# A change to a kernel

A Trainium2 kernel in raw Bass. Each change is traced through the code before it is run; then its result is given, and at the end why.

## The inputs

From the reference program:

~~~python
D_MODEL = 1024
BATCH = 1
SEQ = 1024
DEPTH = 1
DEC_BATCH = 8
DEC_SEQ = 16
PAST_LEN = 256
CHUNK = 64
EPS = 1e-6
NEG_INF = -1e30
N_HEADS_A = 8
N_KV_A = 2
GROUP_A = N_HEADS_A // N_KV_A
HEAD_DIM_A = 64
WINDOW = 128
WIN_CHUNKS = WINDOW // CHUNK
BAND = (WIN_CHUNKS + 1) * CHUNK
N_HEADS_B = 4
DK_B = 128
DV_B = 256
Q_A = N_HEADS_A * HEAD_DIM_A
KV_A = N_KV_A * HEAD_DIM_A
Q_B = N_HEADS_B * DK_B
V_B = N_HEADS_B * DV_B
D_IN = Q_A + 2 * KV_A + 2 * Q_B + 2 * V_B + 2 * D_MODEL
SPLITS = (Q_A,
          Q_A + KV_A,
          Q_A + 2 * KV_A,
          Q_A + 2 * KV_A + Q_B,
          Q_A + 2 * KV_A + 2 * Q_B,
          Q_A + 2 * KV_A + 2 * Q_B + V_B,
          Q_A + 2 * KV_A + 2 * Q_B + 2 * V_B)
N_KEYS = 128
N_EXPERTS = N_KEYS * N_KEYS
PEER_HEADS = 8
PEER_QDIM = 256
PEER_HALF = PEER_QDIM // 2
PEER_TOPK = 16
PEER_BLOCK = 128
kernel_name = 'streaming_swa_retention_peer_step'
_drawn_inputs = setup_inputs
def setup_inputs(seed: int = 0) -> dict:
    key = jax.random.key(seed)
    ks = jax.random.split(key, 20)
    f32 = jnp.float32
    def nrm(k, shape, scale):
        return jax.random.normal(k, shape, f32) * scale
    return {
        'x_prompt': nrm(ks[0], (BATCH, SEQ, D_MODEL), 1.0),
        'x_sample': nrm(ks[1], (DEC_BATCH, DEC_SEQ, D_MODEL), 1.0),
        'cache_swa_k': nrm(ks[2], (DEPTH, DEC_BATCH, WINDOW, N_KV_A, HEAD_DIM_A), 1.0),
        'cache_swa_v': nrm(ks[3], (DEPTH, DEC_BATCH, WINDOW, N_KV_A, HEAD_DIM_A), 1.0),
        'state_ret': nrm(ks[4], (DEPTH, DEC_BATCH, N_HEADS_B, DK_B, DV_B), 0.5),
        'norm_mix': 1.0 + nrm(ks[5], (DEPTH, D_MODEL), 0.01),
        'w_in': nrm(ks[6], (DEPTH, D_MODEL, D_IN), D_MODEL ** -0.5),
        'b_gate': nrm(ks[7], (DEPTH, 2 * D_MODEL), 0.02),
        'attn_sinks': nrm(ks[8], (DEPTH, N_HEADS_A), 0.5),
        'w_branch_a': nrm(ks[9], (DEPTH, Q_A, D_MODEL), Q_A ** -0.5),
        'w_branch_b': nrm(ks[10], (DEPTH, V_B, D_MODEL), V_B ** -0.5),
        'w_out': nrm(ks[11], (DEPTH, D_MODEL, D_MODEL), D_MODEL ** -0.5),
        'norm_ffn': 1.0 + nrm(ks[12], (DEPTH, D_MODEL), 0.01),
        'peer_w_q': nrm(ks[13], (DEPTH, D_MODEL, PEER_HEADS * PEER_QDIM), D_MODEL ** -0.5),
        'peer_sub_k1': nrm(ks[14], (DEPTH, N_KEYS, PEER_HALF), PEER_HALF ** -0.5),
        'peer_sub_k2': nrm(ks[15], (DEPTH, N_KEYS, PEER_HALF), PEER_HALF ** -0.5),
        'peer_u': nrm(ks[16], (DEPTH, N_EXPERTS, D_MODEL), D_MODEL ** -0.5),
        'peer_v': nrm(ks[17], (DEPTH, N_EXPERTS, D_MODEL), PEER_HEADS ** -0.5),
        'norm_final': 1.0 + nrm(ks[18], (D_MODEL,), 0.01),
    }
def setup_inputs(seed=0):
    import zlib
    import numpy as np
    out = dict(_drawn_inputs(seed))
    spreads = {}
    factors = {'norm_mix': 3.317,
     'b_gate': 5.9,
     'attn_sinks': 33.064,
     'norm_ffn': 12.088,
     'norm_final': 33.398}
    for name, (base, spread) in spreads.items():
        noise = np.random.default_rng([zlib.crc32(name.encode()), seed]).standard_normal(out[name].shape)
        drawn = base * np.exp(spread * noise) if base else spread * noise
        out[name] = jnp.asarray(drawn.astype(out[name].dtype))
    for name, factor in factors.items():
        out[name] = (out[name] * factor).astype(out[name].dtype)
    return out
~~~

## The kernel

This version passes the check below. Parts that the changes do not touch are left out, as marked.

~~~python
import math
from contextlib import ExitStack
import concourse.bass as bass
import numpy as np
from concourse import mybir
P = 128
D = 1024
KT = D // P
SEQ, DEC_B, DEC_S = 1024, 8, 16
NB = 1 + SEQ // P
CHUNK, WINDOW, EPS, NEG = 64, 128, 1e-6, -1e30
HA, KV, GRP, HD = 8, 2, 4, 64
HB, DK, DV = 4, 128, 256
QA, KA, VA, QB, KB, VB, RG, GA, GB, D_IN = (0, 512, 640, 768, 1280, 1792, 2816, 3840, 4864, 5888)
WT = 16
WC = D_IN // WT
NKEY, PH, TOPK = 128, 8, 16
# ... lines 18 to 24 stand in the diff
f32 = mybir.dt.float32
u32 = mybir.dt.uint32
ALU = mybir.AluOpType
ACT = mybir.ActivationFunctionType
AX = mybir.AxisListType
def shape_tables():
# ... lines 31 to 36 left out
    row = np.arange(P)
    ks = np.arange(WINDOW + DEC_S)[None, :]
    alibi_s = -slopes[row // DEC_S][:, None] * np.abs(WINDOW + (row % DEC_S)[:, None] - ks)
# ... lines 40 to 55 left out
class Steps:
    def __init__(self, eng, sem, base=0):
        self.eng, self.sem, self.base, self.n = eng, sem, base, 0
    def did(self, ins):
        ins.then_inc(self.sem, 1)
        self.n += 1
    def settle(self):
        self.eng.wait_ge(self.sem, self.base + self.n)
DVE_B = 2
# ... lines 65 to 67 left out
STEPS_B = STEPS_C + 2 * DVE_C
STEPS_P = STEPS_B + (NB - 2) * DVE_B
def trunk_kernel(nc, t, o):
    V, S, G, T = nc.vector, nc.scalar, nc.gpsimd, nc.tensor
    ctx = ExitStack()
    with ctx:
        def sb(stack, name, shape, dt=f32):
            return stack.enter_context(nc.sbuf_tensor(name, shape, dt))
        def sem(name):
            return ctx.enter_context(nc.semaphore(name))
        def dram(name, shape, dt=f32):
            return nc.dram_tensor(name, shape, dt, kind="Internal").ap()
        z_d = dram("z_d", (NB * P, D_IN))
        x1_d = dram("x1_d", (NB * P, D))
        h2_d = dram("h2_d", (NB * P, D))
# ... lines 83 to 88 stand in the diff
        def bank(b, n=1):
            return ps[:, b:b + n, :].rearrange("p b n -> p (b n)")
        def rows(ap, blk):
            return ap[bass.ds(blk * P, P), :] if not isinstance(blk, int) else ap[blk * P:(blk + 1) * P, :]
        s_xt, s_x, s_g, s_kv = sem("s_xt"), sem("s_x"), sem("s_g"), sem("s_kv")
        s_w = [sem(f"s_w{i}") for i in range(2)]
        s_ssq, s_ms, s_sq, s_rstd, s_xg = sem("s_ssq"), sem("s_ms"), sem("s_sq"), sem("s_rstd"), sem("s_xg")
        s_mm, s_zact = sem("s_mm"), sem("s_zact")
        s_zst = [sem(f"s_zst{i}") for i in range(2)]
        s_pool, s_z1 = sem("s_pool"), sem("s_z1")
# ... lines 99 to 103 left out
        with ExitStack() as a:
# ... lines 105 to 108 left out
            ssq = sb(a, "ssq", [P, NB])
            junk = sb(a, "junk", [P, 2, D])
            with nc.Block() as block:
                @block.sync
                def _(sp):
# ... lines 114 to 123 left out
                    for q in range(4):
                        sp.wait_ge(s_zact, 2 * (WT // 4) * (q + 1))
                        cols = slice(q * (WT // 4) * WC, (q + 1) * (WT // 4) * WC)
# ... lines 127 to 129 left out
                def _(act):
# ... lines 131 to 138 left out
                    for n in range(WT):
                        for b in range(2):
                            m = 2 * n + b
                            act.wait_ge(s_mm, m + 1)
                            S.activation((Z1 if b else Z)[:, n * WC:(n + 1) * WC], ps[:, m % AB, 0:WC], ACT.Copy, scale=rstd[:, b:b + 1]).then_inc(s_zact, 1)
                @block.vector
                def _(v):
# ... lines 146 to 150 left out
                    V.tensor_scalar(ssq[:], ssq[:], 1.0 / D, EPS, ALU.mult, ALU.add).then_inc(s_ms, 1)
# ... lines 152 to 154 left out
                def _(pe):
                    pe.wait_ge(s_xg, KT)
                    for n in range(WT):
# ... lines 158 to 168 left out
        names = ("z1 z1b zq z2 xld t1 qkv scores sm_s sm_m sm_mx sm_neg sm_d es exp den rden prob pt ptc oat "
                 "oatc st atm ro rok kvp stn stats var rs rstd yn silu ysil yt ytc ga gates ya mixa "
                 "mixb mix mixt mixtc wo x1 ssq2 ms2 sq2 r2 h2 x1st h2st keep kdec").split()
        s = {n: sem("b_" + n) for n in names}
        s_bw, s_bt, s_cache, s_stl, s_sto = sem("b_weights"), sem("b_tables"), sem("b_cache"), sem("b_state_in"), sem("b_state_out")
# ... lines 174 to 184 stand in the diff
                ("Pr", [HA, 2 * P]),
                ("PT", [HA, 2, P]),
# ... lines 187 to 189 left out
        with first as b_:
# ... lines 191 to 212 left out
            def load_mixers(sp, blk, half):
                sp.dma_start(mixers[half], rows(z_d[:, 0:RG], blk)).then_inc(s["z1b" if half else "z1"], 16)
# ... lines 215 to 340 left out
                V.tensor_tensor(X[:], X[:], bank(6, 2), ALU.add).then_inc(s["x1"], 1)
# ... lines 342 to 348 left out
            with nc.Block() as block:
# ... lines 350 to 454 left out
                def _(v):
# ... lines 456 to 464 left out
                    diag = bass.AP(tensor=qm[:].tensor, offset=qm[:].offset,
# ... lines 466 to 553 left out
        def dve_block(v, blk, half, merge):
# ... lines 555 to 560 left out
            q.then_inc(s["kdec"], 1)
            step.did(V.tensor_copy(va[:, 1], z(VA, P, half)))
            v.wait_ge(s["t1"], blk + 1)
# ... lines 564 to 570 stand in the diff
            V.scalar_tensor_tensor(Pr[:, :, 0:P], sc[:, :, 0:P], HD ** -0.5, alibi_c[:] if blk == 1 else alibi[:, :, 0:P], ALU.mult, ALU.add).then_inc(s["sm_s"], 1)
            v.wait_ge(s["st"], blk + 1)
# ... lines 573 to 594 stand in the diff
            for h in range(HB):
                q = V.scalar_tensor_tensor(st[:, h, :], st[:, h, :], math.exp(P * LOG_DECAY[h]),
                                           ps[:, 4 + h // 2, (h % 2) * DV:(h % 2 + 1) * DV], ALU.mult, ALU.add)
# ... lines 598 to 602 left out
        def z(lo, n, half=0):
            if lo < VB:
                return zqk[:, lo:lo + n]
            return zv[:, half, lo - VB:lo - VB + n] if lo < RG else gates[:, lo - RG:lo - RG + n]
        def load_keys_part(sp, blk):
            sp.dma_start(zqk[:], rows(z_d[:, 0:VB], blk)).then_inc(s["zq"], 16)
        def load_values_part(sp, blk):
            sp.dma_start(zv[:, blk % 2], rows(z_d[:, VB:RG], blk)).then_inc(s[HALF[blk % 2]], 16)
# ... lines 611 to 613 left out
        def load_gates(sp, blk):
            sp.dma_start(gates[:], rows(z_d[:, RG:], blk)).then_inc(s["z2"], 16)
# ... lines 616 to 641 left out
        IXD1 = sb(mid, "IXD1", [P, NK], u32)
        GD1 = sb(mid, "GD1", [P, NK])
        with ExitStack() as b_:
# ... lines 645 to 648 left out
            def dve_point(v, blk, j):
                pass
            with nc.Block() as block:
# ... lines 652 to 663 left out
                def _(g):
                    g.wait_ge(s_wb, 16 * 5)
                    g.sem_inc(s_pool, 1)
# ... lines 667 to 684 left out
                def _(v):
# ... lines 686 to 691 left out
                    dve_gate(v, 1)
                    dve_merge(v, 1)
                    dve_residual(v, 1)
# ... lines 695 to 705 stand in the diff
                ("VV", [16, TOPK], f32), ("II", [16, TOPK], u32), ("IF", [16, TOPK], f32), ("CA", [PH, TOPK * TOPK], f32),
                ("BV", [PH, TOPK], f32), ("BP", [PH, TOPK], u32), ("AU", [2, NK], u32), ("AF", [2, NK], f32),
                ("I12", [2, NK], f32), ("IX", [NK], u32), ("GT", [PH, TOPK], f32), ("GS", [PH], f32), ("IXD", [NK], u32),
                ("GD", [NK], f32), ("DOT", [NK], f32), ("GE", [NK], f32), ("WG", [NK], f32), ("nf", [D], f32), ("m4", [4], f32))]
        def load_search(sp):
            sp.dma_start(kt[:, 0], t["sub_k1t"]).then_inc(s_cw, 16)
            sp.dma_start(kt[:, 1], t["sub_k2t"]).then_inc(s_cw, 16)
            sp.dma_start(io[:], t["iota16"]).then_inc(s_cw, 16)
            for k in range(KT):
                sp.dma_start(wq[:, k], t["peer_w_q"][k * P:(k + 1) * P, :]).then_inc(s_cw, 16)
# ... lines 716 to 739 left out
        def act_keys_second(act, blk):
# ... lines 741 to 746 left out
            S.activation((SC1 if blk else SC)[:].rearrange("p k n -> p (k n)"), bank(4, 4), ACT.Copy).then_inc(c["v1"], 1)
# ... lines 748 to 750 left out
        def act_gelu(act, blk, grp):
            act.wait_ge(d["act"], PH * blk + grp + 1)
            cols = slice(grp * UG, (grp + 1) * UG)
            S.activation(GE[:, cols], DOT[:, cols], ACT.Gelu_apprx_tanh).then_inc(d["gelu"], 1)
        def act_norm(act, blk):
            act.wait_ge(d["y"], blk + 1)
# ... lines 757 to 767 stand in the diff
                if (kind, n % UG) == ("u", 0) and grp == PH - 1:
                    g.wait_ge(d["ixl"], blk + 1)
# ... lines 770 to 776 stand in the diff
        def dve_maxima(vals, src, lo, n, step):
            for i in range(n):
                q = V.max(vals[:, i, lo:lo + 8], src[:, i, :])
            step.did(q)
        def dve_places(pos, vals, src, lo, n):
            for i in range(n):
                q = V.max_index(pos[:, i, lo:lo + 8], vals[:, i, lo:lo + 8], src[:, i, :])
# ... lines 784 to 789 left out
        def dve_keys(part, v, blk, step):
# ... lines 791 to 794 left out
            elif part == 5:
                v.wait_ge(c["scc"], blk + 2)
# ... lines 797 to 845 left out
            elif part == 19:
                v.wait_ge(c["ge"], blk + 1)
                V.tensor_reduce(GS[:], GT[:], op=ALU.add, axis=AX.X).then_inc(c["gsum"], 1)
# ... lines 849 to 851 left out
                V.tensor_tensor(GT[:], GT[:], GS[:].unsqueeze(2).to_broadcast([P, PH, TOPK]), ALU.mult).then_inc(c["gate"], 1)
        def dve_hand_over(v, blk):
            v.wait_ge(c["gate"], blk + 1)
            V.tensor_copy((GD1 if blk else GD)[:], GT[:].rearrange("p h k -> p (h k)")).then_inc(d["gtc"], 1)
        def dve_hand_over_places(v, blk):
            v.wait_ge(c["idx"], blk + 1)
            V.tensor_copy(IXD[:, 0:NK - UG], IX[:, 0:NK - UG]).then_inc(d["ixd"], 1)
        def dve_hand_over_last_places(v):
            V.tensor_copy(IXD[:, NK - UG:], IX[:, NK - UG:]).then_inc(d["ixl"], 1)
        FIRST_PART = 7
        def dve_experts(v, blk, more):
            if more:
                step = Steps(v, s_vstep, STEPS_C + DVE_C * (blk + 1))
            v.wait_ge(s_h2, 16)
            v.wait_ge(d["gtc"], blk + 2)
            for n in range(2 * NK):
                kind, grp = ORDER[n // UG]
                k = grp * UG + n % UG
                if more and n % (UG // 2) == 0:
                    part = n // (UG // 2) - FIRST_PART
                    if 0 <= part < PARTS:
                        dve_keys(part, v, blk + 1, step)
                if kind == "v" and n % UG == 0:
                    cols = slice(grp * UG, (grp + 1) * UG)
                    v.wait_ge(d["gelu"], PH * blk + grp + 1)
                    V.tensor_tensor(WG[:, cols], GE[:, cols], GD[:, cols], ALU.mult).then_inc(d["wgt"], 1)
                    v.wait_ge(d["wgt"], PH * blk + grp + 1)
                    if more and grp == PH - 1:
# ... lines 880 to 886 stand in the diff
                    V.tensor_tensor_reduce(out=row, in0=row, in1=H2[:], scale=1.0, scalar=0.0, op0=ALU.mult,
                                           op1=ALU.add, accum_out=DOT[:, k:k + 1]).then_inc(d["freed"], 1)
                    if n % UG == UG - 1:
                        v.wait_ge(d["freed"], 2 * NK * blk + RING + n + 1)
                        v.sem_inc(d["act"], 1)
                elif k < 2:
                    V.tensor_scalar(ACC[:, k], row, WG[:, k:k + 1], None, ALU.mult).then_inc(d["freed"], 1)
                else:
                    v.wait_ge(d["freed"], 2 * NK * blk + RING + n - 1)
                    V.scalar_tensor_tensor(ACC[:, k % 2], row, WG[:, k:k + 1], ACC[:, k % 2], ALU.mult, ALU.add).then_inc(d["freed"], 1)
            v.wait_ge(d["freed"], 2 * NK * blk + RING + 2 * NK)
            V.tensor_tensor(ACC[:, 0], ACC[:, 0], ACC[:, 1], ALU.add).then_inc(d["accz"], 1)
# ... lines 899 to 910 stand in the diff
                wq = sb(q_, "wq_s", [P, KT, PH * 256])
                Q = sb(q_, "Q_s", [P, 16, P])
                qT = sb(q_, "qT_s", [P, 16, P])
            ring = sb(m, "ring_s", [P, RING, D])
            ACC = sb(m, "ACC_s", [P, 2, D])
# ... lines 916 to 929 stand in the diff
                    sp.dma_start(H[:], rows(h2_d, 0)).then_inc(c["hld"], 16)
                    load_search(sp)
# ... lines 932 to 935 left out
                    sp.dma_start(nf[:], t["norm_final"].to_broadcast([P, D])).then_inc(d["nf"], 16)
                    sp.wait_ge(c["ht"], 1)
                    sp.dma_start(H[:], rows(h2_d, 1)).then_inc(c["hld"], 16)
                    sp.wait_ge(c["v1"], 3)
# ... lines 940 to 948 stand in the diff
                @block.tensor
                def _(pe):
                    pe.wait_ge(s_cw, 16 * (KT + 3))
# ... lines 952 to 955 left out
                    for tile in range(WT):
                        pe.wait_ge(s_w[tile % 2], 16 * (WT // 4) + 16 * (tile // 2) + 16)
                        for b in range(PB):
                            n = tile * PB + b
                            pe.wait_ge(s_zact, 2 * WT + n + 1)
# ... lines 961 to 965 left out
                def _(act):
                    act.sem_inc(c["v1"], 1)
                    act.sem_inc(s_zact, AB)
# ... lines 969 to 971 left out
                    for n in range(WT * PB):
                        if n == GATES_AT:
                            act_gates(act, 0)
                        if n == GATES1_AT:
# ... lines 976 to 981 stand in the diff
                        act.wait_ge(s_mm, 2 * WT + n + 1)
                        S.activation(zo[:, tile % 2, b, :], ps[:, n % AB, 0:WC], ACT.Copy, scale=rstd[:, b + 2:b + 3]).then_inc(s_zact, 1)
# ... lines 984 to 989 stand in the diff
                @block.vector
                def _(v):
                    v.sem_inc(c["scc"], 1)
                    v.sem_inc(d["gtc"], 1)
                    v.sem_inc(d["freed"], RING)
# ... lines 995 to 997 left out
                    v.wait_ge(s_cw, 16 * (KT + 3))
                    v.wait_ge(d["nf"], 16)
# ... lines 1000 to 1002 left out
                    assert step.n == DVE_C, step.n
                    dve_hand_over(v, 0)
# ... lines 1005 to 1010 stand in the diff
                    g.sem_inc(d["pool"], 1)
# ... lines 1012 to 1024 stand in the diff
            PT, HO = over(Pr, yT)
            ru = sb(b_, "ru", [P, PG, D])
            rv = sb(b_, "rv", [P, PG, D])
            AC1 = sb(b_, "AC1", [P, D])
# ... lines 1029 to 1039 stand in the diff
                    v.wait_ge(s_ring[8 + k % PG], BASE_R + 16 * (k // PG + 1))
# ... lines 1041 to 1063 stand in the diff
                S.activation(GE1[:, set_columns(i)], DOT1[:, set_columns(i)], ACT.Gelu_apprx_tanh).then_inc(d["gelu"], 1)
            def pool_values(g, grp):
                if grp:
                    g.wait_ge(d["accz"], BASE_V + grp * PG)
# ... lines 1068 to 1082 stand in the diff
                    load_keys_part(sp, 2)
# ... lines 1084 to 1089 stand in the diff
                    for src, dst in ((KA, o["kp"]), (VA, o["vp"])):
                        sp.dma_start(dst, z_d[(NB - 1) * P:, src:src + P]).then_inc(s_copy, 16)
                    for blk in range(2, NB):
# ... lines 1093 to 1098 left out
                        if blk > 2:
                            sp.wait_ge(s["mixt"], blk)
                            load_gates(sp, blk)
                            sp.wait_ge(s["x1"], blk)
                            sp.dma_start(rows(x1_d, blk - 1), X[:]).then_inc(s["x1st"], 16)
                            sp.wait_ge(s["h2"], blk)
                            sp.dma_start(rows(h2_d, blk - 1), HO[:]).then_inc(s["h2st"], 16)
                            sp.wait_ge(s["x1st"], 16 * blk)
# ... lines 1107 to 1113 stand in the diff
                    sp.dma_start(rows(x1_d, NB - 1), X[:]).then_inc(s["x1st"], 16)
                    sp.wait_ge(s["h2"], NB)
                    sp.dma_start(rows(h2_d, NB - 1), HO[:]).then_inc(s["h2st"], 16)
                    sp.wait_ge(d["yo"], 2)
                    sp.dma_start(rows(o["y"], 1), ru[:, 2]).then_inc(d["yst"], 16)
                    sp.wait_ge(s["x1st"], 16 * NB)
                    sp.wait_ge(s["h2st"], 16 * NB)
                    sp.wait_ge(d["yst"], 16 * 2)
                    sp.wait_ge(s_sto, 16 * HB + 16)
                    sp.wait_ge(s_copy, 16 * 6)
# ... lines 1124 to 1137 stand in the diff
                    pe_block(pe, 2, 0, False)
                    pe.wait_ge(s_wb, 16 * 8)
                    for blk in range(3, NB):
# ... lines 1141 to 1146 left out
                def _(act):
# ... lines 1148 to 1156 left out
                    S.activation(ru[:, 2], AC1[:], ACT.Square, accum_out=m41[:, 0:1]).then_inc(d["ssq"], 1)
                    act.wait_ge(d["ms"], 2)
                    S.activation(m41[:, 2:3], m41[:, 1:2], ACT.Sqrt).then_inc(d["sq"], 1)
# ... lines 1160 to 1177 stand in the diff
                    V.tensor_scalar(m41[:, 1:2], m41[:, 0:1], 1.0 / D, EPS, ALU.mult, ALU.add).then_inc(d["ms"], 1)
                    v.wait_ge(d["sq"], 2)
                    V.reciprocal(m41[:, 3:4], m41[:, 2:3]).then_inc(d["r"], 1)
                    v.wait_ge(d["r"], 2)
                    v.wait_ge(d["nf"], 32)
                    V.scalar_tensor_tensor(ru[:, 2], AC1[:], m41[:, 3:4], ru[:, 1], ALU.mult, ALU.mult).then_inc(d["yo"], 1)
        mid.close()
        RS = 8
        GK = 2
        GR, DR = 8, 4
        e = {n: c[n] for n in "hld ht htc q qc qt qtc sc v1 scc hcp".split()}
        e |= {n: d[n] for n in "gelu gtc ixd ixl y ssq ms sq r yo yst x1 nf".split()}
# ... lines 1190 to 1198 stand in the diff
        with ExitStack() as m:
            kt, io, H, hT, SC, VV, II, IF, CA, BV, BP, AU, AF, I12, IX, GT, GS, IXD, GD, DOT, GE, WG, nf, m4 = search_buffers(m, "_p")
            wq = sb(m, "wq", [P, KT, PH * 256])
            Q = sb(m, "Q", [P, 16, P])
            qT = sb(m, "qT", [P, 16, P])
            ring = sb(m, "ring", [P, RS, 2 * D])
# ... lines 1205 to 1208 left out
            gdi = sb(m, "gdi", [P, GR, P])
# ... lines 1210 to 1282 left out
            def act_diagonals(act, blk, g):
                cols = slice(g * GK, (g + 1) * GK)
# ... lines 1285 to 1398 left out
                V.tensor_copy(IXD[:, 0:NK - UG], IX[:, 0:NK - UG]).then_inc(e["ixd"], 1)
            def dve_hand_last(v, blk):
                V.tensor_copy(IXD[:, NK - UG:], IX[:, NK - UG:]).then_inc(e["ixl"], 1)
# ... lines 1402 to 1404 left out
                V.tensor_copy(GD[:], GT[:].rearrange("p h k -> p (h k)")).then_inc(e["gtc"], 1)
# ... lines 1406 to 1411 left out
                V.tensor_scalar(m4[:, 1:2], m4[:, 0:1], 1.0 / D, EPS, ALU.mult, ALU.add).then_inc(e["ms"], 1)
# ... lines 1413 to 1416 left out
                V.scalar_tensor_tensor(X1[:], ACC[:], m4[:, 3:4], nf[:], ALU.mult, ALU.mult).then_inc(e["yo"], 1)
            def dve_values(v, blk, before, more):
                if more is not None:
                    step = Steps(v, s_vstep, BEFORE["step"] + DVE_P * (more - 1))
                v.wait_ge(e["hcp"], BEFORE["hcp"] + blk)
                for k in range(NK):
                    row = ring[:, k % RS, 0:D]
# ... lines 1424 to 1443 left out
            with nc.Block() as block:
# ... lines 1445 to 1487 left out
                def _(act):
# ... lines 1489 to 1492 left out
                    with act.Fori(FB + 1, NB - 2) as blk:
# ... lines 1494 to 1499 left out
                def _(v):
                    v.sem_inc(e["diag"], GR)
                    v.wait_ge(s_cw, 32 * (KT + 3))
                    v.wait_ge(e["nf"], BEFORE["nf"] + 16)
                    step = Steps(v, s_vstep, STEPS_P)
# ... lines 1505 to 1510 left out
                    with v.Fori(FB + 1, NB - 2) as blk:
# ... lines 1512 to 1514 left out
                    dve_sum(v, NB - 1)
                    dve_mean(v, NB - 1)
# ... lines 1517 to 1524 stand in the diff
                        for n in range(NK):
                            if n % GK == 0:
                                g.wait_ge(e["free"], BEFORE["free"] + NK * (blk - 1) + n + GK - RS)
                                g.sem_inc(d["pool"], 1)
                            if n == NK - UG:
                                g.wait_ge(e["ixl"], BEFORE["ixl"] + blk)
                                g.sem_inc(d["pool"], 1)
                            g.indirect_dma_start(ring[:, n % RS, :], None, uv_d,
                                                 bass.IndirectOffsetOnAxis(ap=IXD[:, n:n + 1], axis=0)).then_inc(s_ring[n % RS], 16)
def kernel(**inputs):
# ... lines 1535 to 1542 left out
    a = {
        "x": x, "x_t": x.T,
        "w_in": w_in.reshape(KT, P, WT, WC).transpose(2, 1, 0, 3).reshape(WT * P, KT * WC),
# ... lines 1546 to 1571 left out
~~~

## The check

Each version is built for the chip and then run in the instruction-level simulator with its race detector on. The run must end, and the outputs must be finite and agree with the reference within bounds. A version can fail by a data race, a semaphore race, a deadlock, NaN or inf, wrong values, a read of memory that it has not written, or a refusal by the build. The simulator fills memory that was never written with NaN and refuses most reads of bytes that still belong to an earlier tile.

## Change 1, to the kernel above

~~~diff
--- before.py
+++ after.py
@@ -18,7 +18,8 @@
 NEXP = NKEY * NKEY
 NK = PH * TOPK
 EARLY = 1
-TABLE_BS, TABLE_E, TABLE_CS = 44, 88, 128
+TABLE_BS, TABLE_E, TABLE_S, TABLE_CS = 22, 40, 60, 72
+AHEAD = 48
 RING = 16
 LOW = -3.0e38
 LOG_DECAY = [math.log1p(-(2.0 ** (-5.0 - h))) for h in range(HB)]
@@ -83,6 +84,7 @@
         idx_d = dram("idx_d", (NB * P, NK), u32)
         gate_d = dram("gate_d", (NB * P, NK))
         uv_d = dram("uv_d", (NEXP, 2 * D))
+        ac_d = dram("ac_d", (P, D))
         ps = ctx.enter_context(nc.psum_tensor("ps", [P, 8, 512], f32))
         ident = sb(ctx, "ident", [P, P])
         s_const = sem("s_const")
@@ -174,11 +176,14 @@
         s_copy, s_samp, s_wb, s_fin = sem("b_cache_copy"), sem("b_sample_tables"), sem("b_wb_wo"), sem("b_final_rows")
         s_zero, s_qm, s_kdm, s_sread, s_supd, s_smm = sem("b_zero"), sem("b_qm"), sem("b_kdm"), sem("b_sread"), sem("b_supd"), sem("b_smm")
         s_vstep, s_qbd, s_tab = sem("b_dve_step"), sem("b_qbd"), sem("b_prompt_tables")
-        s_uv = sem("b_uv_table")
+        s_uv = [sem(f"b_uv_table{i}") for i in range(2)]
         def pool_table(g, lo, hi):
-            with g.Fori(lo, hi) as part:
-                g.dma_start(uv_d[bass.ds(part * P, P), 0:D], rows(t["peer_u"], part)).then_inc(s_uv, 16)
-                g.dma_start(uv_d[bass.ds(part * P, P), D:], rows(t["peer_v"], part)).then_inc(s_uv, 16)
+            for part in range(lo, hi):
+                if part >= 2:
+                    g.wait_ge(s_uv[part % 2], 32 * (part // 2))
+                    g.sem_inc(s_pool, 1)
+                g.dma_start(uv_d[part * P:(part + 1) * P, 0:D], rows(t["peer_u"], part)).then_inc(s_uv[part % 2], 16)
+                g.dma_start(uv_d[part * P:(part + 1) * P, D:], rows(t["peer_v"], part)).then_inc(s_uv[part % 2], 16)
         def block_buffers(b_, tag):
             return [sb(b_, n + tag, [P] + shape) for n, shape in (
                 ("X", [D]),
@@ -564,7 +569,6 @@
             V.tensor_tensor(qdT[:].rearrange("p h n -> p (h n)"), bank(1), into[:].rearrange("p h n -> p (h n)"), ALU.mult)
             V.tensor_copy(qbT[:].rearrange("p h n -> p (h n)"), bank(1))
             V.tensor_copy(kaT[:, 1], ps[:, 3, 0:P]).then_inc(s["qkv"], 1)
-            dve_point(v, blk, 0)
             v.wait_ge(s["scores"], blk + 1)
             sc = ps[:, 0:4, :].rearrange("p b (h n) -> p (b h) n", h=2)
             V.scalar_tensor_tensor(Pr[:, :, P:], sc[:, :, P:], HD ** -0.5, alibi[:, :, P:], ALU.mult, ALU.add)
@@ -573,22 +577,19 @@
             V.tensor_tensor(atm[:].rearrange("p h n -> p (h n)"), bank(6), intra[:].rearrange("p h n -> p (h n)"), ALU.mult).then_inc(s["atm"], 1)
             dve_softmax(v, blk, 2 * P, sink[:], step)
             dve_probs(v, blk, 2 * P)
+            dve_point(v, blk, 0)
             dve_point(v, blk, 1)
-            dve_point(v, blk, 2)
             if merge:
                 dve_merge(v, blk - 1)
             v.wait_ge(s["pt"], blk + 1)
             V.tensor_copy(PT[:, 4:8].rearrange("p h c n -> p (h c n)"), bank(2, 2)).then_inc(s["ptc"], 1)
-            dve_point(v, blk, 3)
+            dve_point(v, blk, 2)
             v.wait_ge(s["oat"], blk + 1)
             V.tensor_copy(oaT[:].rearrange("p j n -> p (j n)"), bank(0)).then_inc(s["oatc"], 1)
             V.tensor_copy(kaT[:, 0], kaT[:, 1])
             V.tensor_copy(va[:, 0], va[:, 1]).then_inc(s["keep"], 1)
             dve_retention_norm(v, blk, 2, step)
-            dve_point(v, blk, 4)
-            dve_point(v, blk, 5)
-            if blk == NB - 1:
-                dve_point(v, blk, 6)
+            dve_point(v, blk, 3)
             if merge:
                 dve_residual(v, blk - 1)
             v.wait_ge(s["kvp"], blk)
@@ -695,11 +696,12 @@
                     dve_norm2(v, 1)
         c = {n: sem("c_" + n) for n in "hld ht hcp htc q qc qt qtc sc scc v1 cand b2 ab abf idxf idx gd ge gsum gr gate".split()}
         d = {n: sem("d_" + n) for n in "x1 nf freed gelu act wgt accz y ssq ms sq r yo yst ixl ixd pool gtc".split()}
-        s_cw, s_cgate, s_h2 = sem("c_weights"), sem("c_carry"), sem("c_h2")
+        s_cw, s_cgate, s_h2, s_ac = sem("c_weights"), sem("c_carry"), sem("c_h2"), sem("c_ahead")
         s_ring = [sem(f"d_ring{i}") for i in range(RING)]
         UG = NK // PH
         ORDER = [("u", 0)] + [x for g in range(1, PH) for x in (("u", g), ("v", g - 1))] + [("v", PH - 1)]
-        USES = 2 * NK // RING
+        ORDER1 = [("u", 0), ("u", 1), ("v", 0), ("u", 2), ("v", 1), ("v", 2)]
+        USES, USES1 = 2 * NK // RING, 2 * AHEAD // RING
         def search_buffers(stack, tag):
             return [sb(stack, n + tag, [P] + shape, dt) for n, shape, dt in (
                 ("kt", [2, NKEY], f32), ("io", [TOPK], f32), ("H", [D], f32), ("hT", [KT, P], f32), ("SC", [16, NKEY], f32),
@@ -757,11 +759,11 @@
             S.activation(ACC[:, 1], ACC[:, 0], ACT.Square, accum_out=m4[:, 0:1]).then_inc(d["ssq"], 1)
             act.wait_ge(d["ms"], blk + 1)
             S.activation(m4[:, 2:3], m4[:, 1:2], ACT.Sqrt).then_inc(d["sq"], 1)
-        def pool_gathers(g, blk):
+        def pool_gathers(g, blk, order, index):
             g.wait_ge(d["ixd"], blk + 1)
             g.sem_inc(d["pool"], 1)
-            for n in range(2 * NK):
-                kind, grp = ORDER[n // UG]
+            for n in range(len(order) * UG):
+                kind, grp = order[n // UG]
                 if n % 4 == 0:
                     g.wait_ge(d["freed"], 2 * NK * blk + n + 4)
                     g.sem_inc(d["pool"], 1)
@@ -770,7 +772,7 @@
                     g.sem_inc(d["pool"], 1)
                 k = grp * UG + n % UG
                 gather = g.indirect_dma_start(ring[:, n % RING, :], None, t["peer_u"] if kind == "u" else t["peer_v"],
-                                              bass.IndirectOffsetOnAxis(ap=IXD[:, k:k + 1], axis=0))
+                                              bass.IndirectOffsetOnAxis(ap=index[:, k:k + 1], axis=0))
                 gather.then_inc(s_ring[n % RING], 16)
         def carry(v):
             v.sem_inc(s_cgate, 1)
@@ -880,7 +882,7 @@
                         dve_hand_over(v, blk + 1)
                 if more and n == 2 * NK - UG // 2:
                     v.wait_ge(c["idx"], blk + 2)
-                    V.tensor_copy(IXD1[:], IX[:])
+                    V.tensor_copy(IXD1[:], IX[:]).then_inc(d["ixd"], 1)
                 row = ring[:, n % RING, :]
                 v.wait_ge(s_ring[n % RING], USES * 16 * blk + 16 * (n // RING + 1))
                 if kind == "u":
@@ -899,12 +901,38 @@
             v.wait_ge(d["accz"], blk + 1)
             v.wait_ge(d["x1"], 16 * blk + 16)
             V.tensor_tensor(ACC[:, 0], ACC[:, 0], X1[:], ALU.add).then_inc(d["y"], 1)
+        def dve_norm(v, blk):
             v.wait_ge(d["ssq"], blk + 1)
             V.tensor_scalar(m4[:, 1:2], m4[:, 0:1], 1.0 / D, EPS, ALU.mult, ALU.add).then_inc(d["ms"], 1)
             v.wait_ge(d["sq"], blk + 1)
             V.reciprocal(m4[:, 3:4], m4[:, 2:3]).then_inc(d["r"], 1)
             v.wait_ge(d["r"], blk + 1)
             V.scalar_tensor_tensor(X1[:], ACC[:, 0], m4[:, 3:4], nf[:], ALU.mult, ALU.mult).then_inc(d["yo"], 1)
+        def dve_experts_ahead(v):
+            v.wait_ge(s_h2, 32)
+            v.wait_ge(d["gtc"], 3)
+            base = 2 * NK + RING
+            for n in range(2 * AHEAD):
+                kind, grp = ORDER1[n // UG]
+                k = grp * UG + n % UG
+                if kind == "v" and n % UG == 0:
+                    cols = slice(grp * UG, (grp + 1) * UG)
+                    v.wait_ge(d["gelu"], PH + grp + 1)
+                    V.tensor_tensor(WG[:, cols], GE[:, cols], GD1[:, cols], ALU.mult).then_inc(d["wgt"], 1)
+                    v.wait_ge(d["wgt"], PH + grp + 1)
+                row = ring[:, n % RING, :]
+                v.wait_ge(s_ring[n % RING], USES * 16 + 16 * (n // RING + 1))
+                if kind == "u":
+                    V.tensor_tensor_reduce(out=row, in0=row, in1=H2A, scale=1.0, scalar=0.0, op0=ALU.mult,
+                                           op1=ALU.add, accum_out=DOT[:, k:k + 1]).then_inc(d["freed"], 1)
+                    if n % UG == UG - 1:
+                        v.wait_ge(d["freed"], base + n + 1)
+                        v.sem_inc(d["act"], 1)
+                elif k == 0:
+                    V.tensor_scalar(ACCA, row, WG[:, k:k + 1], None, ALU.mult).then_inc(d["freed"], 1)
+                else:
+                    v.wait_ge(d["freed"], base + n)
+                    V.scalar_tensor_tensor(ACCA, row, WG[:, k:k + 1], ACCA, ALU.mult, ALU.add).then_inc(d["freed"], 1)
         with ExitStack() as m:
             kt, io, H, hT, SC, VV, II, IF, CA, BV, BP, AU, AF, I12, IX, GT, GS, IXD, GD, DOT, GE, WG, nf, m4 = search_buffers(m, "_s")
             with ExitStack() as q_:
@@ -916,14 +944,15 @@
             X1 = sb(m, "X1_s", [P, D])
             H2 = sb(m, "H2_s", [P, D])
             SC1 = sb(m, "SC1_s", [P, 16, NKEY])
+            H2A, ACCA = [SC1[:, 8 * i:8 * i + 8, :].rearrange("p k n -> p (k n)") for i in range(2)]
             PB = NB - 2
             xg = sb(m, "xg", [P, KT, PB * P])
             w = sb(m, "w", [P, 2, KT, WC])
             zo = sb(m, "zo", [P, 2, PB, WC])
             z_t = z_d[2 * P:, :].rearrange("(b p) c -> p b c", p=P)
-            GATES_AT, GATES1_AT = 12, 70
+            GATES_AT, GATES1_AT = 4, 56
             def gelu_at(n):
-                return (n - 16) // 12 if 16 <= n < 16 + 12 * PH and (n - 16) % 12 == 0 else None
+                return (n - 11) // 11 if 11 <= n < 11 + 11 * PH and (n - 11) % 11 == 0 else None
             with nc.Block() as block:
                 @block.sync
                 def _(sp):
@@ -940,9 +969,15 @@
                     sp.dma_start(H2[:], rows(h2_d, 0)).then_inc(s_h2, 16)
                     sp.dma_start(X1[:], rows(x1_d, 0)).then_inc(d["x1"], 16)
                     for tile in range(2, WT):
+                        if tile == WT - 2:
+                            sp.wait_ge(c["scc"], 3)
+                            sp.dma_start(H2A, rows(h2_d, 1)).then_inc(s_h2, 16)
                         sp.wait_ge(s_mm, 2 * WT + PB * (tile - 1))
                         sp.dma_start(w[:, tile % 2].rearrange("p k c -> p (k c)"),
                                      t["w_in"][tile * P:(tile + 1) * P, :]).then_inc(s_w[tile % 2], 16)
+                    sp.wait_ge(d["freed"], RING + 2 * NK + 2 * AHEAD)
+                    sp.dma_start(ac_d, ACCA).then_inc(s_ac, 16)
+                    sp.wait_ge(s_ac, 16)
                     sp.wait_ge(d["yo"], 1)
                     sp.dma_start(rows(o["y"], 0), X1[:]).then_inc(d["yst"], 16)
                     sp.wait_ge(d["yst"], 16)
@@ -976,6 +1011,8 @@
                             act_gates(act, 1)
                         if gelu_at(n) is not None:
                             act_gelu(act, 0, gelu_at(n))
+                        if n in (96, 104):
+                            act_gelu(act, 1, (n - 96) // 8)
                         tile, b = n // PB, n % PB
                         if b == 0 and tile >= 2:
                             act.wait_ge(s_zst[tile % 2], 16 * (tile // 2))
@@ -984,6 +1021,7 @@
                         if b == PB - 1:
                             act.wait_ge(s_zact, 2 * WT + AB + n + 1)
                             act.dma_start(z_t[:, :, tile * WC:(tile + 1) * WC], zo[:, tile % 2]).then_inc(s_zst[tile % 2], 16)
+                    act_gelu(act, 1, 2)
                     act_norm(act, 0)
                     for p in range(2):
                         act.wait_ge(s_zst[p], 16 * (WT // 2))
@@ -1005,6 +1043,8 @@
                     dve_hand_over_places(v, 0)
                     dve_hand_over_last_places(v)
                     dve_experts(v, 0, True)
+                    dve_experts_ahead(v)
+                    dve_norm(v, 0)
                 @block.gpsimd
                 def _(g):
                     g.wait_ge(s_cw, 16 * (KT + 3))
@@ -1012,13 +1052,16 @@
                     for p in range(2):
                         g.wait_ge(s_w[p], 16 * (WT // 4) + 16)
                         g.sem_inc(d["pool"], 1)
-                    pool_table(g, TABLE_E, TABLE_CS)
+                    pool_table(g, TABLE_E, TABLE_S)
                     g.wait_ge(c["v1"], 3)
                     g.sem_inc(d["pool"], 1)
-                    pool_gathers(g, 0)
-        PG = 3
-        SET = 6 * PG
-        SETS = NK // SET
+                    pool_gathers(g, 0, ORDER, IXD)
+                    pool_gathers(g, 1, ORDER1, IXD1)
+                    pool_table(g, TABLE_S, TABLE_CS)
+        PG, PTS = 3, 4
+        SET = PTS * PG
+        SETS = (NK - AHEAD) // SET + 1
+        REST = NK - AHEAD
         with ExitStack() as b_:
             (zqk, zv, gates, X, Pr, qbT, kbT, atm, oaT, yn, yT, bg, gf, wa, wb, wo, qaT, qdT, alibi, intra, into,
              outd, kdec, sink, mx, ngm, es, rs, stats, mv, sdv, sm2) = prompt_buffers(b_, "_p")
@@ -1029,11 +1072,11 @@
             H21 = sb(b_, "H21", [P, D])
             DOT1, GE1, WG1 = [sb(b_, n, [P, NK]) for n in ("DOT1", "GE1", "WG1")]
             m41 = sb(b_, "m41", [P, 4])
-            BASE_U, BASE_V, BASE_G, BASE_W, BASE_R = RING + 2 * NK, 1, PH, PH, 16 * USES
+            BASE_U, BASE_V, BASE_G, BASE_W, BASE_R = RING + 2 * NK + 2 * AHEAD, 1, PH + 3, PH + 3, 16 * (USES + USES1)
             def places(grp):
-                return range(grp * PG, min(grp * PG + PG, NK))
+                return range(grp * PG, min(grp * PG + PG, REST))
             def set_columns(i):
-                return slice(i * SET, NK if i == SETS - 1 else (i + 1) * SET)
+                return slice(i * SET, min((i + 1) * SET, REST))
             def dve_expert_dots(v, grp):
                 for k in places(grp):
                     row = ru[:, k % PG, :]
@@ -1041,23 +1084,23 @@
                     V.tensor_tensor_reduce(out=row, in0=row, in1=H21[:], scale=1.0, scalar=0.0, op0=ALU.mult,
                                            op1=ALU.add, accum_out=DOT1[:, k:k + 1]).then_inc(d["freed"], 1)
             def dve_expert_values(v, grp):
-                if grp % 6 == 0 and grp // 6 < SETS:
-                    cols = set_columns(grp // 6)
-                    v.wait_ge(d["gelu"], BASE_G + grp // 6 + 1)
-                    V.tensor_tensor(WG1[:, cols], GE1[:, cols], GD1[:, cols], ALU.mult).then_inc(d["wgt"], 1)
-                    v.wait_ge(d["wgt"], BASE_W + grp // 6 + 1)
+                if grp % PTS == 0:
+                    cols = set_columns(grp // PTS)
+                    v.wait_ge(d["gelu"], BASE_G + grp // PTS + 1)
+                    V.tensor_tensor(WG1[:, cols], GE1[:, cols], GD1[:, AHEAD + cols.start:AHEAD + cols.stop], ALU.mult).then_inc(d["wgt"], 1)
+                    v.wait_ge(d["wgt"], BASE_W + grp // PTS + 1)
                 for k in places(grp):
                     row = rv[:, k % PG, :]
                     v.wait_ge(s_ring[11 + k % PG], BASE_R + 16 * (k // PG + 1))
                     if k == 0:
-                        V.tensor_scalar(AC1[:], row, WG1[:, k:k + 1], None, ALU.mult).then_inc(d["accz"], 1)
+                        v.wait_ge(s_ac, 32)
                     else:
                         v.wait_ge(d["accz"], BASE_V + k)
-                        V.scalar_tensor_tensor(AC1[:], row, WG1[:, k:k + 1], AC1[:], ALU.mult, ALU.add).then_inc(d["accz"], 1)
+                    V.scalar_tensor_tensor(AC1[:], row, WG1[:, k:k + 1], AC1[:], ALU.mult, ALU.add).then_inc(d["accz"], 1)
             def dve_point(v, blk, j):
-                grp = 6 * (blk - 2) + j
-                if blk > 2 and j < 6:
-                    dve_expert_values(v, grp - 6)
+                grp = PTS * (blk - 2) + j
+                if blk > 2:
+                    dve_expert_values(v, grp - PTS)
                 dve_expert_dots(v, grp)
             def act_set(act, i):
                 act.wait_ge(d["freed"], BASE_U + set_columns(i).stop)
@@ -1068,15 +1111,16 @@
                     g.sem_inc(d["pool"], 1)
                 for k in places(grp):
                     g.indirect_dma_start(rv[:, k % PG, :], None, t["peer_v"],
-                                         bass.IndirectOffsetOnAxis(ap=IXD1[:, k:k + 1], axis=0)).then_inc(s_ring[11 + k % PG], 16)
+                                         bass.IndirectOffsetOnAxis(ap=IXD1[:, AHEAD + k:AHEAD + k + 1], axis=0)).then_inc(s_ring[11 + k % PG], 16)
             def pool_dots(g, grp):
-                if grp:
+                if grp and grp * PG < REST:
                     g.wait_ge(d["freed"], BASE_U + grp * PG)
                     g.sem_inc(d["pool"], 1)
                 for k in places(grp):
                     g.indirect_dma_start(ru[:, k % PG, :], None, t["peer_u"],
-                                         bass.IndirectOffsetOnAxis(ap=IXD1[:, k:k + 1], axis=0)).then_inc(s_ring[8 + k % PG], 16)
-            LAST = 6 * SETS
+                                         bass.IndirectOffsetOnAxis(ap=IXD1[:, AHEAD + k:AHEAD + k + 1], axis=0)).then_inc(s_ring[8 + k % PG], 16)
+            LAST = PTS * (SETS - 1)
+            TAIL = -(-REST // PG)
             with nc.Block() as block:
                 @block.sync
                 def _(sp):
@@ -1084,6 +1128,7 @@
                     load_values_part(sp, 2)
                     load_tables(sp)
                     sp.dma_start(H21[:], rows(h2_d, 1)).then_inc(s_h2, 16)
+                    sp.dma_start(AC1[:], ac_d).then_inc(s_ac, 16)
                     load_gates(sp, 2)
                     load_rows(sp, 2)
                     load_branches(sp)
@@ -1107,7 +1152,7 @@
                             load_rows(sp, blk)
                     sp.wait_ge(s["stn"], NB)
                     sp.dma_start(o["sp"].rearrange("(h p) v -> p h v", p=DK), st[:]).then_inc(s_sto, 16)
-                    sp.wait_ge(d["freed"], BASE_U + NK)
+                    sp.wait_ge(d["freed"], BASE_U + REST)
                     sp.dma_start(ru[:, 0], rows(x1_d, 1)).then_inc(d["x1"], 16)
                     sp.dma_start(ru[:, 1], t["norm_final"].to_broadcast([P, D])).then_inc(d["nf"], 16)
                     sp.wait_ge(s["x1"], NB)
@@ -1124,14 +1169,13 @@
                 @block.gpsimd
                 def _(g):
                     for blk in range(2, NB):
-                        for j in range(7 if blk == NB - 1 else 6):
-                            grp = 6 * (blk - 2) + j
-                            if blk > 2 and j < 6:
-                                pool_values(g, grp - 6)
+                        for j in range(PTS):
+                            grp = PTS * (blk - 2) + j
+                            if blk > 2:
+                                pool_values(g, grp - PTS)
                             pool_dots(g, grp)
-                            if TABLE_CS + grp < NEXP // P:
-                                pool_table(g, TABLE_CS + grp, TABLE_CS + grp + 1)
-                    for grp in range(LAST - 6, LAST + 1):
+                            pool_table(g, TABLE_CS + 2 * grp, TABLE_CS + 2 * grp + 2)
+                    for grp in range(LAST, TAIL):
                         pool_values(g, grp)
                 @block.tensor
                 def _(pe):
@@ -1160,18 +1204,17 @@
                 @block.vector
                 def _(v):
                     v.wait_ge(s_tab, 16 * 14)
-                    v.wait_ge(s_h2, 32)
+                    v.wait_ge(s_h2, 48)
                     for blk in range(2, NB):
                         dve_block(v, blk, blk % 2, blk > 2)
                     dve_gate(v, NB - 1)
-                    for grp in range(LAST - 6, LAST - 3):
+                    for grp in range(LAST, TAIL - 1):
                         dve_expert_values(v, grp)
                     dve_merge(v, NB - 1)
-                    for grp in range(LAST - 3, LAST + 1):
-                        dve_expert_values(v, grp)
+                    dve_expert_values(v, TAIL - 1)
                     dve_residual(v, NB - 1)
                     dve_norm2(v, NB - 1)
-                    v.wait_ge(d["accz"], BASE_V + NK)
+                    v.wait_ge(d["accz"], BASE_V + REST)
                     v.wait_ge(d["x1"], 32)
                     V.tensor_tensor(AC1[:], AC1[:], ru[:, 0], ALU.add).then_inc(d["y"], 1)
                     v.wait_ge(d["ssq"], 2)
@@ -1190,9 +1233,9 @@
         e |= {"dot": d["act"], "gdi": d["wgt"], "diag": d["accz"], "free": d["freed"], "h3": sem("e_h3")}
         FB = 1 + EARLY
         BEFORE = {"hld": 16, "ht": 1, "htc": 1, "q": 6, "qc": 2, "qt": 0, "qtc": 2, "sc": 0, "v1": 1, "scc": 2, "hcp": -1,
-                  "gelu": PH + SETS - NK // GK, "gtc": 2, "ixd": 0, "ixl": 0, "y": 1, "ssq": 1, "ms": 1, "sq": 1, "r": 1, "yo": 1,
-                  "yst": 16, "x1": 16, "nf": 32, "dot": PH - NK, "gdi": PH + SETS - NK, "diag": 1 + GR, "free": RING + 2 * NK,
-                  "h3": -16, "ring": 16 * USES - 16 * (NK // RS), "step": STEPS_P - 20}
+                  "gelu": BASE_G + SETS - NK // GK, "gtc": 2, "ixd": 1, "ixl": 0, "y": 1, "ssq": 1, "ms": 1, "sq": 1, "r": 1, "yo": 1,
+                  "yst": 16, "x1": 16, "nf": 32, "dot": PH + 3 - NK, "gdi": BASE_W + SETS - NK, "diag": BASE_V + REST + GR - NK,
+                  "free": BASE_U + REST - NK, "h3": -16, "ring": BASE_R - 16 * (NK // RS), "step": STEPS_P - 20}
         KEYS_H, KEYS_Q, KEYS_T, KEYS_S = 0, 12, 48, 68
         HALVES = 25
         DVE_P = 20
@@ -1517,8 +1560,9 @@
                     dve_out(v, NB - 1)
                 @block.gpsimd
                 def _(g):
-                    g.wait_ge(s_uv, 32 * (NEXP // P))
-                    g.sem_inc(d["pool"], 1)
+                    for i in range(2):
+                        g.wait_ge(s_uv[i], 32 * (NEXP // P // 2))
+                        g.sem_inc(d["pool"], 1)
                     with g.Fori(FB, NB) as blk:
                         g.wait_ge(e["ixd"], BEFORE["ixd"] + blk)
                         g.sem_inc(d["pool"], 1)
~~~

### Trace

1. Hunks in order.
- Table limits become 22, 40, 60, 72, and `AHEAD = 48`.
- `ac_d` (P, D) is added in DRAM.
- `s_uv` becomes two semaphores. `pool_table` is unrolled, with a wait per part.
- `dve_block` has four `dve_point` calls instead of six or seven, and point 0 moves behind `dve_probs`.
- `s_ac`, `ORDER1` and `USES1` are new. `pool_gathers` takes an order and an index buffer.
- The `IXD1` copy increments `ixd`. `dve_norm` is split off and `dve_experts_ahead` is new.
- `H2A` and `ACCA` are halves of `SC1`. `GATES_AT`, `GATES1_AT` and `gelu_at` change.
- SP loads `H2A` and stores `ACCA`. ACT gains three gelus. Pool gathers 96 more rows.
- The last prompt-B part runs sets of 12 over `REST` = 80 places, with new bases, a preloaded `AC1`, and new `BEFORE` values.

2. Table. `g.wait_ge(s_uv[part % 2], 32 * (part // 2))`: part 2 waits for 32 on s_uv[0], exactly part 0's two DMAs. Part 41 waits for 640 on s_uv[1], the 20 odd parts 1 to 39. Part 127 waits for 2016. Each value is everything issued so far on that semaphore, so no partial completion of a later DMA can meet it. The printed ranges are 40..60, 60..72, and 72+2·grp for grp 0..27, ending at 128. The calls below 40 are in left-out lines. The final wait is 32·64 on each semaphore, which matches 64 parts per parity.

3. Ahead gathers. `g.wait_ge(d["ixd"], blk + 1)` with blk 1 needs 2. The first increment is from `dve_hand_over_places`, the second from the `IXD1` copy, which waits for `idx` 2. The slot wait is `2 * NK * blk + n + 4`. At n=0 it is 260, and with the initial 16 that means 244 uses are freed, covering uses 240..243, whose slots are refilled. At n=92 it is 352, meaning 336 uses, again covering the old occupants. The `ixl` wait needs grp 7, which `ORDER1` never has, and `IXD1` is copied whole.

4. Ahead on DVE. base = 272.
- Slot semaphores: block 0 gives 16 uses (256), and ahead gives 6 (96). n=0 waits for 272 and n=95 for 352. Both are exact.
- Group u0 ends with a wait for 288 and `act` reaches 9. v0 begins at n=32 and waits for `gelu` 9.
- The product's write of WG[0:16] follows the wait for freed 304, so every block-0 reader of WG has finished.
- v with k=0 writes `ACCA` at n=32. The next waits for base+33, which includes it. Across u2 the wait at n=64 is base+64, again covering the last accumulation.
- GD1 is complete at `gtc` 3, from 1 + 1 + 1.

5. Do `H2A` and `ACCA` overwrite scores still wanted? SP waits for `scc` 3 before it loads `H2A`. The semaphore starts at 1 from `v.sem_inc(c["scc"], 1)`, and part 5 waits for blk+2, hence 3 for block 1. The incrementing instruction is left out. DVE itself has passed that wait before `ACCA` is written. The printed lines are consistent with `scc` as the end of score reading, and later parts work on gates and indices. Block 1's only printed score writer is the ACT copy, already past `v1` 3. Each slice is 8·128 = 1024 contiguous fp32, legal for DMA and for DVE.

6. Can the wait for `s_h2` 16 be met by the `H2A` DMA? That DMA follows `scc` 3, produced within `dve_experts`, after DVE passed the 16 wait. It cannot. The ahead code waits for 32 and the next part for 48; there are three loads.

7. Could ACT's moved points close a cycle? Gelu g of block 0 now sits at 11+11g: 11, 22, ..., 88. `GATES1_AT` = 56 lies between gelu 4 (55) and gelu 5 (66). Before, 70 lay between 64 and 76. So DVE can still run up to n=192 before it needs gelu 5, exactly as far as previously. `GATES_AT` = 4 still precedes gelu 0. At n=96 ACT waits for `act` 9, which needs block 0's last gelu (88, issued), the gathers, and `H2A`. SP reaches tile 14 after `s_mm` for tile 11, whose outputs are n ≤ 83, and then waits for `scc` 3, needing DVE only near part 5 (n=96). Nothing there needs ACT past 88. Then 104 is gelu 1, whose u1 precedes v0. Gelu 2 comes after the loop, and v1, which waits for gelu 1, follows u2. The cycle does not exist.

8. The norm. `y` is raised before the ahead work. ACT runs `act_norm` after gelu (1,2), and `dve_norm` waits for `ssq` 1. ACC and m4 are untouched by the ahead code. SP's store of `ACCA` waits for freed 368 = 16+256+96, the last accumulation, and `s_ac` 16 is waited for before the reload is issued in the next block. The DRAM round trip is ordered by that semaphore, which the Trainium skill's DMA page requires.

9. Last prompt part. REST=80, SET=12, SETS = 80//12+1 = 7; the last set is 72..80. Blocks 2..8 give grp 0..27. grp 26 holds 78, 79; grp 27 is empty, and its wait is skipped by `grp * PG < REST`. Values run grp 0..23 in the blocks, then `range(24, 26)` and 26. Pool issues `range(24, 27)`. All 80 are matched.
- Freed: BASE_U=368; grp 1 waits for 371, grp 26 for 446; final 448.
- BASE_R=352: k=0 waits for 368 on slots 8 and 11. That is correct for slots 8..13 after 22 uses.
- `accz`: before k=0 it is 1. k=1 waits for 2; the end wait is 81. At k=0, `s_ac` 32 guards `AC1`.
- WG1 is indexed locally, while GD1 and IXD1 are shifted by 48: columns 48..128. Correct.

10. Do the moved points starve ACT's `act_set`? Its calls are left out. The number of sets was 128//18 = 7 and is still 7. Set i's dots end at point 3, behind `dve_retention_norm`, where old points 4 to 6 stood. First use of a set now comes later in the block, not earlier. Set 6 needs freed 448, reached at point 2 of block 8. Old call positions remain feasible. Pool order V(g−4), D(g) equals DVE order, so the small rings cannot interlock. The new point 0 has no buffer in common with softmax.

11. `BEFORE`. Counts on leaving: gelu 18, wgt 18, act 11, accz 81, freed 448, slots 0..7 at 352, ixd 2. The formulas give gelu and gdi BASE+SETS minus a block's share, dot 11−128, diag 81+8−128 = −39, free 320, ring 352−256, ixd 1. free for blk 2, n 0 is 320+128+2−8 = 442, meeting 448 minus the ring lag, as before. The steps are unchanged, since no point uses `step`.

12. Space: no SBUF tile is added and there are two more semaphores. A count of the printed ones gives about 155 against the 256 on the core, of which some are reserved.

13. Weighing. No fault follows from the printed lines. The riskiest new access is `H2A`/`ACCA` over `SC1`, closed by `sp.wait_ge(c["scc"], 3)`, with its increment unseen. The next risk is ACT's order, closed by gelu 4 at 55 before 56. The forecast is that the version passes.

Verdict before the run: it passes the check (chance of passing: 83 in 100).

### Result

The version passed the check.

## Why change 1 passed

A near version failed with a semaphore race:

~~~text
SemaphoreRace: Pool (I-543) waits for semaphore $192 b_uv_table >= 32, which can be met by Pool (I-538) (incremented it to 16), Pool (I-539) (incremented it to 32) and also by Pool (I-540) (incremented it to 48), Pool (I-541) (incremented it to 64): on hardware the wait may pass after either.
~~~

From that version to this one:

~~~diff
--- before.py
+++ after.py
@@ -177,12 +177,12 @@
         s_zero, s_qm, s_kdm, s_sread, s_supd, s_smm = sem("b_zero"), sem("b_qm"), sem("b_kdm"), sem("b_sread"), sem("b_supd"), sem("b_smm")
         s_vstep, s_qbd, s_tab = sem("b_dve_step"), sem("b_qbd"), sem("b_prompt_tables")
-        s_uv = sem("b_uv_table")
+        s_uv = [sem(f"b_uv_table{i}") for i in range(2)]
         def pool_table(g, lo, hi):
             for part in range(lo, hi):
                 if part >= 2:
-                    g.wait_ge(s_uv, 32 * (part - 1))
+                    g.wait_ge(s_uv[part % 2], 32 * (part // 2))
                     g.sem_inc(s_pool, 1)
-                g.dma_start(uv_d[part * P:(part + 1) * P, 0:D], rows(t["peer_u"], part)).then_inc(s_uv, 16)
-                g.dma_start(uv_d[part * P:(part + 1) * P, D:], rows(t["peer_v"], part)).then_inc(s_uv, 16)
+                g.dma_start(uv_d[part * P:(part + 1) * P, 0:D], rows(t["peer_u"], part)).then_inc(s_uv[part % 2], 16)
+                g.dma_start(uv_d[part * P:(part + 1) * P, D:], rows(t["peer_v"], part)).then_inc(s_uv[part % 2], 16)
         def block_buffers(b_, tag):
             return [sb(b_, n + tag, [P] + shape) for n, shape in (
@@ -1561,6 +1561,7 @@
                 @block.gpsimd
                 def _(g):
-                    g.wait_ge(s_uv, 32 * (NEXP // P))
-                    g.sem_inc(d["pool"], 1)
+                    for i in range(2):
+                        g.wait_ge(s_uv[i], 32 * (NEXP // P // 2))
+                        g.sem_inc(d["pool"], 1)
                     with g.Fori(FB, NB) as blk:
                         g.wait_ge(e["ixd"], BEFORE["ixd"] + blk)
~~~

The easiest place to break is the throttle in `pool_table`, which lets two parts be in flight. Part `p` increments `s_uv[part % 2]` and waits for `32 * (part // 2)`, which is every increment issued so far on that semaphore. Part 2 needs 32 on `s_uv[0]` when only part 0's two DMAs have used it. Part 3 needs 32 on `s_uv[1]`, and part 127 needs 2016 from 63 earlier odd parts. No later DMA can supply the count.

The near version kept one `s_uv` and waited for `32 * (part - 1)`. At part 2 that is 32, while four increments, worth 64, were already issued. The message names them: I-538 and I-539, and equally I-540 and I-541, can meet the wait of I-543. They are likely the pairs of parts 0 and 1.

The rule comes from the message and from the Trainium skill's DMA page: two DMAs in flight on one semaphore can fill each other's count, so where a wait counts only one of them, each in-flight slot needs its own.

The last wait now takes `32 * (NEXP // P // 2)` = 2048 on each semaphore, from 64 parts of each parity. The early wait guards no data in the printed lines, since the parts write disjoint rows of `uv_d`. Its effect on a chip was not run.

The trace in hindsight. The forecast was right. Step 2 decided it: "exactly part 0's two DMAs" is the property that the near version lacked, and its figures 640 and 2016 recount correctly. The other recounts hold too: 244 and 336 uses in step 3, freed 448 in step 9, and -39 and 442 in step 11. Step 2 left the table calls below 40 unseen. Step 5 rested on the unprinted `scc` increment, and step 10 on the unprinted `act_set` calls. Step 12 counted only the printed semaphores. The pass settles these for the simulator's check, with no race, hang or wrong value found; it settles nothing about the chip.

To carry over. When a DMA loop gains a throttle that leaves earlier transfers in flight, check that each wait counts every increment on its semaphore that is ordered neither after the wait nor after the increments it counts, and give each in-flight slot its own semaphore where it does not.
